# A change to a kernel

A Trainium2 kernel in Tile. Each change is traced through the code before it is run; then its result is given, and at the end why.

## The inputs

From the reference program:

~~~python
D_MODEL = 1024
BATCH = 1
SEQ = 256
DEPTH = 2
ROPE_THETA = 500000.0
ROPE_FRACTION = 4
NORM_EPS = 1e-6
Q_BLOCK = 128
H_A = 4
DH_A = 64
H_B = 4
DK_B = 128
DV_B = 128
CONV_B = 4
CHUNK_B = 64
H_C = 8
Q_LORA_C = 256
KV_LORA_C = 128
NOPE_C = 64
ROPE_C = 32
V_C = 64
H_D = 8
DH_D = 64
DIL_GROUPS = ((128, 1), (512, 4), (2048, 16))
N_DIL = 3
D_BLOCK = 128
N_BRANCH = 4
BRANCH_W = 512
DEEPNORM_ALPHA = (2.0 * DEPTH) ** 0.25
DEEPNORM_BETA = (8.0 * DEPTH) ** -0.25
IN_SPLITS = (
    H_A * 2 * DH_A, H_A * 2 * DH_A, H_A * 2 * DH_A,
    H_B * DK_B, H_B * DK_B, H_B * DV_B, H_B, H_B,
    Q_LORA_C, KV_LORA_C, ROPE_C,
    3 * N_DIL * H_D * DH_D,
    N_BRANCH * BRANCH_W,
    N_BRANCH * D_MODEL,
)
D_IN = sum(IN_SPLITS)
kernel_name = 'hybrid_gated_diff_delta_mla_dilated'
~~~

The reference program's inputs, by name, type and shape:

~~~text
x: float32 [1, 256, 1024]
c: float32 [1, 1024]
positions: int32 [1, 256]
w_ada: float32 [2, 1024, 3072]
b_ada: float32 [2, 3072]
w_in: float32 [2, 1024, 14248]
conv_b: float32 [2, 4, 1536]
a_log: float32 [2, 4]
dt_bias: float32 [2, 4]
out_norm_b: float32 [2, 128]
lambda_q1: float32 [2, 64]
lambda_k1: float32 [2, 64]
lambda_q2: float32 [2, 64]
lambda_k2: float32 [2, 64]
subln_g: float32 [2, 128]
q_norm_c: float32 [2, 256]
w_uq: float32 [2, 256, 768]
kv_norm_c: float32 [2, 128]
w_ukv: float32 [2, 128, 1024]
w_br: float32 [2, 4, 512, 1024]
w_out: float32 [2, 1024, 1024]
ln_g: float32 [2, 1024]
ln_b: float32 [2, 1024]
~~~

## The kernel

This version passes the check below. Parts that the changes do not touch are left out, as marked.

~~~python
import math
from contextlib import ExitStack
import numpy as np
import concourse.bass as bass
import concourse.tile as tile
from concourse import mybir
from concourse._compat import with_exitstack
F32 = mybir.dt.float32
F32R = mybir.dt.float32r
BF16 = mybir.dt.bfloat16
U8 = mybir.dt.uint8
I32 = mybir.dt.int32
# ... lines 13 to 16 left out
P = 128
DM = 1024
S = 256
DEPTH = 2
# ... lines 21 to 23 left out
THETA = 500000.0
LEVELS = (16, 32)
# ... lines 26 to 57 stand in the diff
    for name, n in (("c", 8), ("b_ada", 48), ("conv", 96), ("subln", 2), ("onorm", 2),
                    ("qn", 4), ("kvn", 2), ("lam", 8)):
# ... lines 60 to 63 left out
CF = {}
# ... lines 65 to 79 left out
        lo, hi = CF[name]
# ... lines 81 to 107 left out
def _layout(a):
    f32 = np.float32
    L = DEPTH
    out = {}
    out["x"] = np.ascontiguousarray(a["x"][0].reshape(2, P, DM).transpose(1, 0, 2))
    out["pos"] = np.ascontiguousarray(a["positions"][0].reshape(2, P).T)
    w = a["w_ada"].reshape(L, 4, 2, P, 3, DM)
    cols = [w[..., 0:2, q * UW:(q + 1) * UW].reshape(L, 4, 2, P, 512) for q in range(4)]
# ... lines 116 to 136 stand in the diff
    out["wukv"] = np.ascontiguousarray(w.transpose(0, 3, 1, 2, 4)).reshape(L, 2, P, 512)
    sm = np.zeros((P, NSM), f32)
    def put(name, v):
        lo, hi = SM[name]
        sm[:v.shape[0], lo:hi] = v.reshape(v.shape[0], hi - lo)
    put("c", a["c"][0].reshape(8, P).T)
# ... lines 143 to 160 left out
def kernel_body(ctx: ExitStack, tc: tile.TileContext, d, out, dbg=None, nlayers=DEPTH):
    nc = tc.nc
    V, A, T, G = nc.vector, nc.scalar, nc.tensor, nc.gpsimd
    def pool(name, bufs, **kw):
        return ctx.enter_context(tc.tile_pool(name=name, bufs=bufs, **kw))
    cpool = pool("cpool", 1)
# ... lines 167 to 172 left out
    s2 = pool("s2", 2)
# ... lines 174 to 176 left out
    def slab(which, shape, name):
        free = int(np.prod(shape[1:]))
        assert free <= 512, (name, shape)
        t = slabs[which].tile([P, 512], F32, tag="slab", name=name)[:shape[0], 0:free]
        if len(shape) == 3:
            t = t.rearrange("p (a b) -> p a b", b=shape[2])
        elif len(shape) == 4:
            t = t.rearrange("p (a b c) -> p a b c", b=shape[2], c=shape[3])
        return t
    def bank(which, shape, name):
        return banks[which].tile(shape, F32, tag=which, name=name)
    def fl(a):
        return a.rearrange("p a b -> p (a b)")
# ... lines 190 to 197 left out
    n0 = CF["tri"][0]
    nc.sync.dma_start(cf[:, 0:n0], d["cf"][:, 0:n0])
    def smc(name, i=0, n=1):
        lo = SM[name][0]
        return sm[:, lo + i:lo + i + n]
    def cfc(name, i=0):
        lo = CF[name][0] + i * P
        return cf[:, lo:lo + min(P, CF[name][1] - lo)]
    ident = cfc("ident")
    cb = cpool.tile([P, NCB], BF16, name="cb")
    cu = cpool.tile([P, 2, P], U8, name="cu")
# ... lines 209 to 211 left out
    maskb = cb[:, 1408:1536]
    negh = cpool.tile([P, 16], F32, name="negh")
# ... lines 214 to 221 stand in the diff
        a = V.tensor_scalar(bt, src, bias, None, ALU.add)
        b = G.tensor_tensor(dst, bt, negh[:, 0:n], ALU.pow)
        if mark:
            marks[f"eps{mark}"], marks[f"pow{mark}"] = a, b
    cth = cpool.tile([P, 8], F32, name="cth")
    A.activation(cth, smc("c", 0, 8), AF.Tanh, scale=0.5)
# ... lines 228 to 238 left out
    gateb = [None] * DEPTH
# ... lines 240 to 263 left out
        acc = slab("b", [P, 512], f"ada0{g}")
# ... lines 265 to 272 left out
        acc = slab("b", [P, 512], f"ada{l}{g}")
# ... lines 274 to 287 left out
    rt = {}
    def load_constants():
# ... lines 290 to 328 left out
        for lo, n in ((0, 8), (8, 16)):
            cc = cpool.tile([P, 2, 2, n], F32, name=f"cc{n}")
            ss = cpool.tile([P, 2, 2, n], F32, name=f"ss{n}")
# ... lines 332 to 335 left out
        lo = SM["lam"][0]
# ... lines 337 to 339 left out
        T.matmul(lps, ones, lamp, start=True, stop=True)
        lame = cpool.tile([P, 2, DEPTH], F32, name="lame")
        A.activation(lame, lps.rearrange("p (a b) -> p a b", a=2), AF.Exp)
        V.tensor_tensor(nlam, lame[:, 1, :], lame[:, 0, :], ALU.subtract)
        for l in range(DEPTH):
# ... lines 345 to 357 stand in the diff
        flat = []
        for i in insts:
            flat += i if isinstance(i, (list, tuple)) else [i]
# ... lines 361 to 374 stand in the diff
        mv = tiny.tile([P, 2], F32, tag="bnmv", name=f"bnmv{name}")
        V.bn_aggr(mv, fl(st))
        rs = tiny.tile([P, 1], F32, tag="bnrs", name=f"bnrs{name}")
        rstd(rs, mv[:, 1:2], EPS, 1, "ln", name)
        return mv[:, 0:1], rs
    def normalise(dst, src, t, st, name):
        mu, rs = ln_end(st, name)
        nmr = tiny.tile([P, 1], F32, tag="nmr", name=f"nmr{name}")
        marks[f"nmr{name}"] = V.scalar_tensor_tensor(nmr, mu, -1.0, rs, ALU.mult, ALU.mult)
        for u in range(4):
            A.activation(dst[u][:, t, :], src[u][:, t, :], AF.Identity, scale=rs, bias=nmr)
# ... lines 386 to 392 stand in the diff
        mx = tiny.tile([P, 1], F32, tag="mx", name=f"mx_{name}", bufs=6)
        V.tensor_tensor_reduce(out=dst, in0=sc, in1=mask, scale=-1.0, scalar=3.0e38, op0=ALU.add, op1=ALU.min,
                               accum_out=mx)
        A.activation(dst, dst, AF.Exp, scale=-1.0, bias=mx, accum_out=ssum)
    def pair_scores(lhs, rhs, t, tag, name, nb):
        n = P * (t + 1)
        if nb == 1:
            sc2 = bank("sc", [P, 2, n], f"sc_{name}")
            sc = [sc2[:, m, :] for m in range(2)]
        else:
            sc = [bank("sc", [P, n], f"sc{m}_{name}") for m in range(2)]
        for m in range(2):
            T.matmul(sc[m], lhs(m, t), rhs(m, n), start=True, stop=True)
        pr = slab(tag, [P, 2, n], f"pr_{name}")
        sm_ = tiny.tile([P, 2], F32, tag="smx", name=f"smx_{name}", bufs=6)
        for m in range(2):
            softmax(pr[:, m, :], sm_[:, m:m + 1], sc[m], caus[:, (1 - t) * P:2 * P], f"{name}{m}")
        V.reciprocal(sm_, sm_)
        return pr, sm_
    def causal_transpose(prs, m, tag, name):
        pt = bank("pt", [P, 3, P], f"pt_{name}")
        for i, (t, b) in enumerate(((0, 0), (1, 0), (1, 1))):
            T.transpose(pt[:, i, :], prs[t][:, m, b * P:(b + 1) * P], ident)
        pT = slab(tag, [P, 3, P], f"pT_{name}")
        A.copy(pT, pt)
        return pT
    deferred = []
# ... lines 420 to 465 stand in the diff
            for k in range(nk):
                wh, wl = w[f](k * P, P) if len(w) == 2 else w[0](k * UW + f * P, P)
                T.matmul(ps[:, f, :], wh, hh(k), start=(k == 0), stop=False)
                T.matmul(ps[:, f, :], wh, hl(k), start=False, stop=False)
# ... lines 470 to 490 stand in the diff
    streams = []
    def step_streams():
        for st in list(streams):
            st["credit"] += st["rate"]
            while st["credit"] >= 1.0:
# ... lines 496 to 506 left out
    def start(key, gen):
        st = {"gen": gen, "rate": RATE[key], "credit": 0.0}
        streams.append(st)
        return st
    def finish(st):
        while st in streams:
            advance(st)
    def add(srcs, fn):
# ... lines 515 to 527 stand in the diff
            return L.hl[:, k, :]
        def h_part(ts, ks):
            todo_ = [(k, t) for k in ks for t in ts]
            nt = len(ts)
            acts = []
            for c0 in range(0, len(todo_), 4):
                part = todo_[c0:c0 + 4]
                pt = bank("sc", [P, 4, P], f"hT{l}{ts[0]}{part[0][0]}")
                for i, (k, t) in enumerate(part):
                    T.transpose(pt[:, i, :], L.xn[k // 2][:, t, (k % 2) * P:(k % 2 + 1) * P], ident)
                for i in sorted({k // 2 for k, _ in part}):
                    for j in [j for j in range(0, 4, nt) if part[j][0] // 2 == i]:
                        k = part[j][0]
                        dst = L.hf[i][:, k % 2, ts[0] * P:(ts[-1] + 1) * P]
                        src = pt[:, j:j + nt, :].rearrange("p a b -> p (a b)")
# ... lines 543 to 547 left out
                    sl = (slice(None), slice(2 * i, 2 * i + 2), slice(ts[0] * P, (ts[-1] + 1) * P))
                    marks[f"hl{l}{i}"] = split(L.hh[sl], L.hl[sl], L.hf[i][:, :, sl[2]])
                    acts.append(marks["hi"])
            if l > 0:
                in_order(*acts)
            marks[f"h{l}{ks[0] // 2}"] = acts
        def layer_start(w):
# ... lines 555 to 562 stand in the diff
                xs = load_x(d["x"], "x0")
                L.xn = [slab("b", [P, 2, UW], f"xn{l}{u}") for u in range(4)]
                for t in range(2):
                    st = ln_begin(f"a{l}{t}")
# ... lines 567 to 623 stand in the diff
            def fn(w):
                if u == 0:
                    L.qkv = [[slab("b", [P, 2, 4, 64], f"bT{i}{cc}_{l}") for cc in range(2)] for i in range(3)]
                ps = feat_proj(w, hh, hl, 8, f"b{u}_{l}")
                y = slab("b", [P, 2, S], f"cy{u}_{l}")
                for j in range(2):
                    tl = 2 * u + j
                    wc = lambda tap: smc("conv", (l * 12 + tl) * 4 + tap)
                    A.activation(y[:, j, :], ps[:, j, :], AF.Copy, scale=wc(3))
                    for tap in (2, 1, 0):
                        sh = 3 - tap
                        V.scalar_tensor_tensor(y[:, j, sh:S], ps[:, j, 0:S - sh], wc(tap), y[:, j, sh:S],
                                               ALU.mult, ALU.add)
                th = slab("b", [P, 2, S], f"cth{u}_{l}")
                A.activation(th, y, AF.Tanh, scale=0.5)
                for j in range(2):
                    tl = 2 * u + j
                    for cc in range(2):
                        v_ = lambda a: a[:, j, cc * P:(cc + 1) * P].rearrange("p (c i) -> p c i", i=64)
                        V.scalar_tensor_tensor(L.qkv[tl // 4][cc][:, :, tl % 4, :], v_(th), 1.0, v_(y),
                                               ALU.add, ALU.mult)
                if u == 5:
                    L.sb = start("b", branch_b())
# ... lines 647 to 891 left out
        def do_cq(ps):
            L.pcq = ps
            L.sc = start("c", branch_c())
        def branch_c():
            ps, ckv = L.pcq, L.ckv
# ... lines 897 to 903 stand in the diff
            wukv = [slab("q", [P, 512], f"wukv{b}_{l}") for b in range(2)]
# ... lines 905 to 907 left out
                nc.sync.dma_start(wukv[b], d["wukv"][l, b])
# ... lines 909 to 915 stand in the diff
            rope(kpe, ckv[:, :, 128:160].unsqueeze(2), 1, 16, f"kpe{l}")
            yield
            ptc = bank("pt", [P, 2, S], f"ptc{l}")
            for t in range(2):
                for k in range(2):
                    T.transpose(ptc[:, k, t * P:(t + 1) * P], cns[t][:, k * P:(k + 1) * P], ident)
# ... lines 922 to 968 left out
            for hp in range(4):
                prs = []
                for t in range(2):
                    pr, rs = pair_scores(lambda m, t: qT[hp][:, m, t * P:(t + 1) * P],
# ... lines 973 to 979 left out
                po = bank("pt", [P, S], f"cpo{hp}_{l}")
                hs = lambda m: slice((2 * hp + m) * 64, (2 * hp + m + 1) * 64)
                for m in range(2):
                    T.matmul(po[64 * m:64 * m + 64, :], vC[0][:, hs(m)], fl(pTs[m][:, 0:2, :]), start=True, stop=False)
# ... lines 984 to 1008 stand in the diff
                    V.scalar_tensor_tensor(pr[:, 0, :], pr[:, 0, :], rs[:, 0:1], pr[:, 1, :], ALU.mult, ALU.add)
                    prs.append(pr)
                yield
# ... lines 1012 to 1018 stand in the diff
                for t in range(2):
                    A.copy(oas[t][:, h, :], po[:, t, :])
            for t in range(2):
                oa = oas[t]
                sq = slab("d", [P, 4, P], f"sqa{t}_{l}")
                A.activation(sq, oa, AF.Square, scale=128.0 ** -0.5)
                ra = tiny.tile([P, 4], F32, tag="ra", name=f"ra{t}_{l}")
                V.tensor_reduce(ra, sq, AX.X, ALU.add)
                rstd(ra, ra, EPS, 4, "a")
                V.tensor_tensor(oa, oa, ra.unsqueeze(2).to_broadcast([P, 4, P]), ALU.mult)
            yield
            L.oT[0] = [slab("o", [P, 2, S], f"oT0{i}_{l}") for i in range(2)]
            for t in range(2):
                pt = bank("pt", [P, 4, P], f"aot{t}_{l}")
                for h in range(4):
                    T.transpose(pt[:, h, :], oas[t][:, h, :], ident)
                for i in range(2):
                    A.activation(L.oT[0][i][:, :, t * P:(t + 1) * P], pt[:, 2 * i:2 * i + 2, :], AF.Copy,
# ... lines 1037 to 1061 stand in the diff
                for t in range(2):
                    nm = f"{hv}{hp}{m}{t}_{l}"
                    tt = slice(t, S, 2)
                    sc = bank("sc", [P, 512], f"dsc{nm}")
                    T.matmul(sc[:, 0:256], qkv[0, 0][r, hp, tt], qkv[1, 0][r, hp, :], start=True, stop=True)
# ... lines 1067 to 1069 left out
                    pr = slab("d", [P, 512], f"prd{nm}")
# ... lines 1071 to 1076 left out
            for hp in range(2):
                PTs = []
                for m in range(2):
# ... lines 1080 to 1082 left out
                    for t in range(2):
                        pt = bank("pt", [P, 4, P], f"dpt{hv}{hp}{m}{t}_{l}")
# ... lines 1085 to 1087 left out
                        A.copy(PT[t], pt)
                    PTs.append(PT)
                yield
                po = bank("pt", [P, S], f"dpo{hv}{hp}_{l}")
                for t in range(2):
# ... lines 1093 to 1099 stand in the diff
            bh, bl = [None, None], [None, None]
            mgs = {}
            def do_z(u):
                def fn(w):
                    if u == 0:
                        for st in {0: [L.sa], 1: [L.sb], 2: [L.sc], 3: L.sd}[n]:
                            finish(st)
                    ps = feat_proj(w, hh, hl, 8, f"z{n}{u}_{l}")
                    th = slab("p", [P, 2, S], f"zth{n}{u}_{l}")
                    A.activation(th, ps, AF.Tanh, scale=0.5)
                    V.scalar_tensor_tensor(fl(th), fl(th), 1.0, fl(ps), ALU.add, ALU.mult)
                    V.tensor_tensor(th, th, L.oT[n][u], ALU.mult)
                    bh[u] = slab("p", [P, 2, S], f"bh{n}{u}_{l}").bitcast(F32R)
                    bl[u] = slab("p", [P, 2, S], f"bl{n}{u}_{l}").bitcast(F32R)
# ... lines 1114 to 1155 stand in the diff
                    yield from ada_steps(l_, g)
            L.sada = start("ada", steps())
# ... lines 1158 to 1167 left out
        def do_out(w):
            finish(L.sada)
# ... lines 1170 to 1182 stand in the diff
                L.xn = [slab("b", [P, 2, UW], f"xn{l + 1}{u}") for u in range(4)]
                L.xd = dpool.tile([P, 2, DM], F32, tag="xd", name=f"xd{l + 1}")
# ... lines 1185 to 1203 stand in the diff
                mu, rs = ln_end(st, f"p{l}{t}")
                if more:
                    st = ln_begin(f"a{l + 1}{t}")
                for u in range(4):
# ... lines 1208 to 1210 left out
                    if more:
                        V.bn_stats(st[:, u, :], v_)
                        nc.sync.dma_start(L.xd[:, t, u * UW:(u + 1) * UW], v_)
                    else:
                        nc.sync.dma_start(out[t * P:(t + 1) * P, u * UW:(u + 1) * UW], v_)
                if more:
                    normalise(L.xn, xr, t, st, f"a{l + 1}{t}")
# ... lines 1218 to 1224 stand in the diff
        lay = layer_items(l, lay)
    todo = [i for i, (srcs, _) in enumerate(items) if srcs is not None]
    order = list(todo)
# ... lines 1228 to 1235 left out
    for i, (srcs, fn) in enumerate(items):
        if srcs is not None and i not in ready:
            prefetch(i)
        later = [j for j in order if j > i][:AHEAD]
        while later and i + 1 not in starts and any(j in starts for j in later):
            later.pop()
        after = i == 0 or i + 1 in starts
        if later and not after:
            prefetch(later[-1])
# ... lines 1245 to 1254 stand in the diff
    import concourse.bacc as bacc
    from concourse.bass_utils import run_bass_kernel_spmd
    arrays = _layout({k: np.asarray(v) for k, v in inputs.items()})
    nc = bacc.Bacc("TRN2", target_bir_lowering=False, num_devices=1)
    d = {k: nc.dram_tensor(f"in_{k}", v.shape, mybir.dt.from_np(v.dtype), kind="ExternalInput").ap()
# ... lines 1260 to 1265 left out
~~~

## The check

Each version is built for the chip and then run in the instruction-level simulator with its race detector on. The run must end, and the outputs must be finite and agree with the reference within bounds. A version can fail by a data race, a semaphore race, a deadlock, NaN or inf, wrong values, a read of memory that it has not written, or a refusal by the build. The simulator fills memory that was never written with NaN and refuses most reads of bytes that still belong to an earlier tile. Tile gives a tile its slot at its first write; tiles of one tag take their slots in the order in which the code first writes them, while other ready work may be reordered; a deadlock over slots is found when the kernel is built.

## Change 1, to the kernel above

~~~diff
--- before.py
+++ after.py
@@ -26,32 +26,42 @@
 OFF = dict(qa=0, ka=512, va=1024, qb=1536, kb=2048, vb=2560, beta=3072, decay=3076,
            cq=3080, ckv=3336, kpe=3464, qkvd=3496, z=8104, merge=10152)
 UW = 256
+TW = 512
 SLABS = {"b": 20, "q": 14, "c": 4, "d": 6, "tk": 2, "hf": 4, "p": 8, "o": 6}
 BANKS = {"mm": 3, "b": 2, "sc": 2, "pt": 1}
 W_RAW, W_HI, W_LO = 4, 4, 4
 AHEAD = 2
-HT1 = 3
 FIRST_POOL = (0, 1, 2, 3)
 NEARLY = 4
 EARLY_POOL = (0, 1, 2, 3)
 RATE = {"b": 1.0, "c": 2.0, "a": 1.0, "d": 1.0, "ada": 0.7}
-START_VECTOR = ((0, 0), (1, 0), (1, 1), (3, 1))
 def _unit_columns():
     units, where = [], {}
-    def add(name, start, n, feat):
-        where[name] = len(units)
-        for u in range(0, n, UW):
-            units.append((start + u, min(UW, n - u), feat))
-    add("ckv", OFF["ckv"], 160, False)
-    add("b", OFF["qb"], 1536, True)
-    add("cq", OFF["cq"], 256, False)
-    add("a", OFF["qa"], 1536, False)
-    add("d", OFF["qkvd"], 4608, False)
+    def add(name, ranges, feat=False):
+        where.setdefault(name, []).append(len(units))
+        units.append((ranges, feat))
+    d_ = lambda s, g, hv: (OFF["qkvd"] + ((s * 3 + g) * 2 + hv) * UW, UW)
+    add("first", [(OFF["cq"], 416), (OFF["beta"], 8)])
+    for i in range(3):
+        add("a", [(OFF["qa"] + TW * i, TW)])
+    for i in range(6):
+        add("b", [(OFF["qb"] + UW * i, UW)], True)
+    add("dv", [d_(2, 0, 0), d_(2, 0, 1)])
+    for hv in range(2):
+        for pair in DPAIRS:
+            add(f"d{hv}", [d_(s, g, hv) for s, g in pair])
     for n in range(4):
-        add(f"z{n}", OFF["z"] + 512 * n, 512, True)
-        add(f"m{n}", OFF["merge"] + 1024 * n, 1024, True)
-    return units, where
-UNITS, WHERE = _unit_columns()
+        for i in range(2):
+            add(f"z{n}", [(OFF["z"] + 512 * n + UW * i, UW)], True)
+        for i in range(2):
+            add(f"m{n}", [(OFF["merge"] + 1024 * n + TW * i, TW)])
+    pieces, o = [], 0
+    for ranges, feat in units:
+        pieces.append(range(o, o + (2 if feat else 4)))
+        o += len(pieces[-1])
+    return units, where, pieces
+DPAIRS = (((0, 0), (0, 1)), ((0, 2), (1, 0)), ((1, 1), (1, 2)), ((2, 1), (2, 2)))
+UNITS, WHERE, PIECES = _unit_columns()
 SM = {}
 def _small_layout():
     o = 0
@@ -116,21 +126,20 @@
     cols += [w[..., 2, b * 512:(b + 1) * 512] for b in range(2)]
     out["wada"] = np.ascontiguousarray(np.stack(cols, 1).transpose(0, 1, 2, 4, 3, 5))
     w_in = a["w_in"].reshape(L, 8, P, -1)
-    wi = np.zeros((L, len(UNITS), 2, P, 1024), f32)
-    for u, (c0, n, feat) in enumerate(UNITS):
-        cols = np.zeros((L, 8, P, UW), f32)
-        cols[..., :n] = w_in[..., c0:c0 + n]
-        if u == WHERE["ckv"]:
-            cols[..., n:n + 8] = w_in[..., OFF["beta"]:OFF["beta"] + 8]
+    wi = np.zeros((L, PIECES[-1][-1] + 1, P, 1024), f32)
+    for (ranges, feat), pc in zip(UNITS, PIECES):
+        cols = np.concatenate([w_in[..., c0:c0 + n] for c0, n in ranges], -1)
+        n = cols.shape[-1]
         if feat:
-            wi[:, u] = cols.reshape(L, 8, P, 2, P).transpose(0, 3, 2, 1, 4).reshape(L, 2, P, 1024)
+            wi[:, pc[0]:pc[-1] + 1] = cols.reshape(L, 8, P, 2, P).transpose(0, 3, 2, 1, 4).reshape(L, 2, P, 1024)
         else:
-            wi[:, u] = cols.reshape(L, 2, 4, P, UW).transpose(0, 1, 3, 2, 4).reshape(L, 2, P, 1024)
+            wi[:, pc[0]:pc[-1] + 1, :, 0:2 * n] = (cols.reshape(L, 4, 2, P, n).transpose(0, 1, 3, 2, 4)
+                                                   .reshape(L, 4, P, 2 * n))
     out["win"] = wi
-    w = a["w_br"].reshape(L, 4, 4, P, 4, UW)
-    out["wbr"] = np.ascontiguousarray(w.transpose(0, 1, 4, 3, 2, 5)).reshape(L, 4, 4, P, 1024)
-    w = a["w_out"].reshape(L, 2, 4, P, 4, UW)
-    out["wout"] = np.ascontiguousarray(w.transpose(0, 4, 1, 3, 2, 5)).reshape(L, 4, 2, P, 1024)
+    w = a["w_br"].reshape(L, 4, 2, 2, P, 2, TW)
+    out["wbr"] = np.ascontiguousarray(w.transpose(0, 1, 5, 2, 4, 3, 6)).reshape(L, 4, 2, 2, P, 1024)
+    w = a["w_out"].reshape(L, 4, 2, P, 2, TW)
+    out["wout"] = np.ascontiguousarray(w.transpose(0, 4, 1, 3, 2, 5)).reshape(L, 2, 4, P, 1024)
     w = a["w_uq"].reshape(L, 2, P, 768)
     out["wuq"] = np.ascontiguousarray(w.reshape(L, 2, P, 4, 192).transpose(0, 3, 2, 1, 4))
     w = a["w_ukv"].reshape(L, P, 8, 2, 64)
@@ -214,8 +223,6 @@
     G.memset(negh, -0.5)
     ones = cpool.tile([P, P], F32, name="ones")
     G.memset(ones, 1.0)
-    zero = cpool.tile([P, P], BF16, name="zero")
-    G.memset(zero, 0.0)
     marks = {}
     def rstd(dst, src, bias, n, tag, mark=None):
         bt = tiny.tile([P, n], F32, tag=f"rsb{tag}", name=f"rsb{tag}")
@@ -345,13 +352,13 @@
             li = 0.8 - 0.6 * math.exp(-0.3 * l)
             V.tensor_scalar(nlam[:, l:l + 1], nlam[:, l:l + 1], -li, None, ALU.add)
             V.tensor_scalar(subs[:, l:l + 1], smc("subln", l), 1.0 - li, None, ALU.mult)
-    def rope(dst, src, nh, n, name):
-        cc, ss = rt[n]
-        tmp = s2.tile([P, 2, nh, 2 * n], F32, tag="ropet", name=f"ropet_{name}")
-        ccb = cc.rearrange("p t a n -> p t (a n)").unsqueeze(2).to_broadcast([P, 2, nh, 2 * n])
-        ssb = ss.rearrange("p t a n -> p t (a n)").unsqueeze(2).to_broadcast([P, 2, nh, 2 * n])
-        V.tensor_tensor(tmp[:, :, :, 0:n], src[:, :, :, n:2 * n], ssb[:, :, :, 0:n], ALU.mult)
-        V.tensor_tensor(tmp[:, :, :, n:2 * n], src[:, :, :, 0:n], ssb[:, :, :, n:2 * n], ALU.mult)
+    def rope(dst, src, nh, n, name, t=None):
+        cc, ss = (a.rearrange("p t a n -> p t (a n)") for a in rt[n])
+        shape = [P, 2, nh, 2 * n] if t is None else [P, nh, 2 * n]
+        tmp = s2.tile(shape, F32, tag="ropet", name=f"ropet_{name}")
+        ccb, ssb = ((a.unsqueeze(2) if t is None else a[:, t].unsqueeze(1)).to_broadcast(shape) for a in (cc, ss))
+        V.tensor_tensor(tmp[..., 0:n], src[..., n:2 * n], ssb[..., 0:n], ALU.mult)
+        V.tensor_tensor(tmp[..., n:2 * n], src[..., 0:n], ssb[..., n:2 * n], ALU.mult)
         V.tensor_tensor(dst, src, ccb, ALU.mult)
         V.tensor_tensor(dst, dst, tmp, ALU.add)
     def in_order(*insts):
@@ -361,14 +368,6 @@
         for a, b in zip(flat, flat[1:]):
             tc.add_manual_dep(getattr(b, "ins", b), getattr(a, "ins", a).name, mybir.DependencyInfo(mybir.DependencyClass.NoSync, mybir.DependencyReason.SCHED_ONLY),
                               reason="order of issue")
-    def start_order():
-        m = marks
-        in_order(m["his00"], m["mod00"], m["h00"], m["his10"], m["his20"], m["his30"])
-        in_order(m["acc0"][7], m["los00"], m["hl00"], m["los10"])
-        in_order(m["acc2"][4], m["hl01"], m["acc2"][5])
-        in_order(m["acc3"][7], m["hl03"])
-        in_order(m["q0"][35], m["sum01"], m["q0"][36])
-        in_order(m["q1"][23], m["sum02"], m["q1"][24])
     def ln_begin(name):
         return tiny.tile([P, 4, 6], F32, tag="bnst", name=f"bnst{name}", bufs=3)
     def ln_end(st, name):
@@ -386,7 +385,7 @@
     def split(hi, lo, src, eng=V):
         marks["hi"] = A.copy(hi, src)
         if eng is G:
-            parts = (tuple(v[:, j:j + 512] for v in (lo, src, hi)) for j in range(0, src.shape[-1], 512))
+            parts = (tuple(v[:, j:min(j + 512, v.shape[-1])] for v in (lo, src, hi)) for j in range(0, src.shape[-1], 512))
             return [G.tensor_tensor(a, b, c.bitcast(F32), ALU.subtract) for a, b, c in parts]
         return [V.tensor_tensor(lo, src, hi.bitcast(F32), ALU.subtract)]
     def softmax(dst, ssum, sc, mask, name):
@@ -420,46 +419,62 @@
     def flush():
         while deferred:
             deferred.pop(0)()
+    def flush_but_last():
+        while len(deferred) > 1:
+            deferred.pop(0)()
     def natural(a, k, t):
         return a[:, k, t * P:(t + 1) * P]
     def parity(a, k, t):
         return a[:, k, :].rearrange("p (m t) -> p t m", t=2)[:, t, :]
     def load_w(src, name, place=None, eng=V):
+        n = src.shape[-1]
         w = wraw.tile([P, 1024], F32, tag="wr", name=f"wr{name}")
-        nc.sync.dma_start(w, src)
+        nc.sync.dma_start(w[:, 0:n], src)
         if place is None:
             width = 1024
             hi = [whp.tile([P, 1024], F32R, tag="wh", name=f"wh{name}")]
             lo = [wlp.tile([P, 1024], F32R, tag="wl", name=f"wl{name}")]
         else:
-            width = 512
+            width = n // 2
             hi = [slab(place(), [P, 512], f"wh{name}_{j}").bitcast(F32R) for j in range(2)]
             lo = [slab(place(), [P, 512], f"wl{name}_{j}").bitcast(F32R) for j in range(2)]
         marks[f"lo{name}"], marks[f"hi{name}"] = [], []
         for j, (a, b) in enumerate(zip(hi, lo)):
-            marks[f"lo{name}"] += split(a, b, w[:, j * width:(j + 1) * width], eng)
+            m = min(n, width)
+            marks[f"lo{name}"] += split(a[:, 0:m], b[:, 0:m], w[:, j * width:j * width + m], eng)
             marks[f"hi{name}"].append(marks["hi"])
-        def get(c0, n):
-            return tuple(a[c0 // width][:, c0 % width:c0 % width + n] for a in (hi, lo))
+        def get(c0, m):
+            return tuple(a[c0 // width][:, c0 % width:c0 % width + m] for a in (hi, lo))
         return get
     def spare():
         keys = ["q"] * 14 + ["d"] * 2
         return lambda: keys.pop(0)
-    def token_mm(ps, w, ah, al_, t, ks, first, last):
+    def token_mm(ps, w, ah, al_, t, p, first=False, last=False):
+        n = ps.shape[-1]
         ins = []
-        for k in ks:
-            wh, wl = w[k // 4]((k % 4) * UW, UW)
+        for i in range(2):
+            k = 2 * p + i
+            wh, wl = w[p](i * n, n)
             a, b = ah(k, t), al_(k, t)
-            ins.append(T.matmul(ps, a, wh, start=(k == first), stop=False))
-            ins.append(T.matmul(ps, b, wh, start=False, stop=False))
-            ins.append(T.matmul(ps, a, wl, start=False, stop=(k == last)))
+            ins.append(T.matmul(ps, a, wh, start=(first and i == 0), stop=False))
+            ins.append(T.matmul(ps, a, wl, start=False, stop=False))
+            ins.append(T.matmul(ps, b, wh, start=False, stop=(last and i == 1)))
         return ins
-    def token_proj(w, hh, hl, name, sel=natural):
-        ps = bank("mm", [P, 2, UW], name)
-        for t in range(2):
-            token_mm(ps[:, t, :], w, lambda k, t: sel(hh, k, t), lambda k, t: sel(hl, k, t), t, range(8), 0, 7)
-        flush()
-        return ps
+    SKEW = {4: ((0, 0), (1, 0), (0, 1), (2, 0), (1, 1), (3, 0), (2, 1), (3, 1)),
+            2: ((0, 0), (1, 0), (0, 1), (1, 1))}
+    def token_unit(w, ah, al_, name, done):
+        np_ = len(w)
+        ps = [None, None]
+        for p, t in SKEW[np_]:
+            if p == 0:
+                ps[t] = bank("mm", [P, TW], f"{name}{t}")
+            token_mm(ps[t], w, ah, al_, t, p, p == 0, p == np_ - 1)
+            if (p, t) == (1, 0):
+                flush()
+            if p == np_ - 1:
+                done(t, ps[t])
+                if t == 1:
+                    flush_but_last()
     def feat_proj(w, hh, hl, nk, name):
         ps = bank("mm", [P, 2, S], name)
         for f in range(2):
@@ -470,21 +485,22 @@
                 T.matmul(ps[:, f, :], wl, hh(k), start=False, stop=(k == nk - 1))
         flush()
         return ps
-    def rotated_transpose(dst, ps, scale, name):
-        tk = slab("tk", [P, 2, UW], f"tk{name}")
-        tv = tk.rearrange("p t (h n) -> p t h n", n=64)
-        pv = ps.rearrange("p t (h n) -> p t h n", n=64)
-        A.copy(tv[:, :, :, 16:64], pv[:, :, :, 16:64])
-        rope(tv[:, :, :, 0:16], pv[:, :, :, 0:16], 4, 8, name)
+    def rotated_transpose(dsts, scales, ps, t, name):
+        tk = slab("tk", [P, 8, 64], f"tk{name}")
+        pv = ps.rearrange("p (h n) -> p h n", n=64)
+        A.copy(tk[:, :, 16:64], pv[:, :, 16:64])
+        rope(tk[:, :, 0:16], pv[:, :, 0:16], 8, 8, name, t)
+        tf = fl(tk)
         def rest():
-            pt = bank("mm", [P, 2, S], f"tu_{name}")
-            for pr in range(2):
-                for t in range(2):
-                    T.transpose(pt[:, pr, t * P:(t + 1) * P], tk[:, t, pr * P:(pr + 1) * P], ident)
-            if scale == 1.0:
-                A.copy(dst, pt)
-            else:
-                A.mul(dst, pt, scale)
+            pt = bank("mm", [P, 4, P], f"tu_{name}")
+            for pr in range(4):
+                T.transpose(pt[:, pr, :], tf[:, pr * P:(pr + 1) * P], ident)
+            for j, (dst, scale) in enumerate(zip(dsts, scales)):
+                o, i = dst[:, :, t * P:(t + 1) * P], pt[:, 2 * j:2 * j + 2, :]
+                if scale == 1.0:
+                    A.copy(o, i)
+                else:
+                    A.mul(o, i, scale)
         deferred.append(rest)
     items = []
     starts = []
@@ -515,13 +531,17 @@
         items.append((srcs, fn))
     class Layer:
         pass
-    def first_halves(l):
-        return [d["win"][l, WHERE[n] + i, h] for n, i in (("ckv", 0), ("cq", 0), ("a", 0), ("a", 1)) for h in range(2)]
+    def pieces(l, name, i=0):
+        u = WHERE[name][i]
+        n = 1024 if UNITS[u][1] else 2 * sum(n for _, n in UNITS[u][0])
+        return [d["win"][l, q, :, 0:n] for q in PIECES[u]]
+    def first_pieces(l):
+        return pieces(l, "first") + pieces(l, "a", 0)
     def layer_items(l, prev):
         L = Layer()
         L.oT = {}
         def units(name, i=0):
-            return [d["win"][l, WHERE[name] + i, h] for h in range(2)]
+            return pieces(l, name, i)
         def hh(k):
             return L.hh[:, k, :]
         def hl(k):
@@ -555,8 +575,10 @@
             L.hh = hpool.tile([P, 8, S], F32R, tag="hh", name=f"hh{l}")
             L.hl = hpool.tile([P, 8, S], F32R, tag="hl", name=f"hl{l}")
             L.hf = [slab("hf", [P, 2, S], f"hf{l}{i}") for i in range(4)]
-            names = [("ckv", 0), ("cq", 0), ("a", 0), ("a", 1)]
-            ps = [bank("mm" if i < 3 else "b", [P, 2, UW], f"first{i}_{l}") for i in range(4)]
+            n0 = 424
+            ps = [[None, None], [None, None]]
+            def first_bank(i, t):
+                ps[i][t] = bank("b" if (i, t) == (1, 1) else "mm", [P, (n0, TW)[i]], f"first{i}{t}_{l}")
             ah, al_ = lambda k, t: natural(L.hh, k, t), lambda k, t: natural(L.hl, k, t)
             if prev is None:
                 L.xsrc = d["x"]
@@ -567,57 +589,63 @@
                     for u in range(4):
                         V.bn_stats(st[:, u, :], xs[u][:, t, :])
                     normalise(L.xn, xs, t, st, f"a{l}{t}")
-                for p_ in (a.rearrange("p t (b n) -> p (t b) n", n=P) for a in ps):
-                    T.matmul(p_, zero, zero.unsqueeze(1).to_broadcast([P, 4, P]), start=True, stop=False)
+                for i in range(2):
+                    for t in range(2):
+                        first_bank(i, t)
                 place = spare()
-                w = [[None, None] for _ in range(4)]
-                def load_half(i, h):
-                    nm, j = names[i]
-                    w[i][h] = load_w(units(nm, j)[h], f"s{i}{h}", None if i < 2 else place, V if (i, h) in START_VECTOR else G)
+                w = [[None] * 4 for _ in range(2)]
+                def load_piece(i, q):
+                    w[i][q] = load_w(first_pieces(l)[4 * i + q], f"s{i}{q}", place if q % 2 else None,
+                                     G if i == 0 else V)
                 def quarter(q):
                     ins = []
-                    for i in range(4):
+                    for i in range(2):
                         for t in range(2):
-                            ins += token_mm(ps[i][:, t, :], w[i], ah, al_, t, [2 * q, 2 * q + 1], -1, 7 if t == 1 else -1)
+                            ins += token_mm(ps[i][t], w[i], ah, al_, t, q, q == 0, q == 3)
                     marks[f"q{q}"] = ins
                 first_ada(0)
-                for i in range(4):
-                    load_half(i, 0)
+                for i in range(2):
+                    load_piece(i, 0)
                 h_part([0, 1], [0, 1])
                 first_ada(1)
+                for i in range(2):
+                    load_piece(i, 1)
                 h_part([0, 1], [2, 3])
                 quarter(0)
                 first_ada(2)
-                load_half(0, 1)
-                load_half(1, 1)
+                for i in range(2):
+                    load_piece(i, 2)
                 h_part([0, 1], [4, 5])
                 quarter(1)
                 first_ada(3)
-                load_half(2, 1)
-                load_half(3, 1)
+                for i in range(2):
+                    load_piece(i, 3)
                 h_part([0, 1], [6, 7])
                 quarter(2)
                 quarter(3)
-                start_order()
             else:
                 L.xsrc, L.xn = prev.xd, prev.xn
                 w = prev.early + w
-                w = [w[2 * i:2 * i + 2] for i in range(4)]
+                w = [w[0:4], w[4:8]]
                 h_part([0], range(8))
                 for t in range(2):
-                    for i in range(4):
-                        if t == 0 and i == HT1:
-                            h_part([1], range(8))
-                        token_mm(ps[i][:, t, :], w[i], ah, al_, t, range(8), 0, 7)
+                    for i in range(2):
+                        first_bank(i, t)
+                        for p in range(4):
+                            if (t, i, p) == (0, 1, 2):
+                                h_part([1], range(8))
+                            token_mm(ps[i][t], w[i], ah, al_, t, p, p == 0, p == 3)
             do_ckv(ps[0])
-            do_cq(ps[1])
-            take_a(0, ps[2])
-            take_a(1, ps[3])
+            do_cq(ps[0])
+            take_q = take_a(0)
+            for t in range(2):
+                take_q(t, ps[1][t])
         starts.append(len(items))
-        add(None if prev is None else first_halves(l)[NEARLY:NEARLY + 4], layer_start)
+        add(None if prev is None else first_pieces(l)[NEARLY:NEARLY + 4], layer_start)
         def do_ckv(ps):
             L.ckv = sp.tile([P, 2, 168], F32, tag="ckv", name=f"ckv{l}")
-            A.copy(L.ckv, ps[:, :, 0:168])
+            for t in range(2):
+                A.copy(L.ckv[:, t, :], ps[t][:, 256:424])
             if l == 0:
                 load_constants()
         def do_b(u):
@@ -897,7 +925,7 @@
             cst = tiny.tile([P, 2, 2], F32, tag="cst", name=f"cst{l}")
             for t in range(2):
                 sq = slab("c", [P, 256], f"sqc{t}_{l}")
-                A.activation(sq, ps[:, t, :], AF.Square, scale=1.0 / 16, accum_out=cst[:, 0, t:t + 1])
+                A.activation(sq, ps[t][:, 0:256], AF.Square, scale=1.0 / 16, accum_out=cst[:, 0, t:t + 1])
                 A.activation(sq[:, 0:P], ckv[:, t, 0:P], AF.Square, scale=128.0 ** -0.5, accum_out=cst[:, 1, t:t + 1])
             rstd(fl(cst), fl(cst), EPS, 4, "c")
             wuq = [slab("q", [P, 2, 192], f"wuq{hp}_{l}") for hp in range(4)]
@@ -909,7 +937,7 @@
             cns = []
             for t in range(2):
                 cn = slab("c", [P, 384], f"cn{t}_{l}")
-                V.tensor_scalar(cn[:, 0:256], ps[:, t, :], cst[:, 0, t:t + 1], None, ALU.mult)
+                V.tensor_scalar(cn[:, 0:256], ps[t][:, 0:256], cst[:, 0, t:t + 1], None, ALU.mult)
                 V.tensor_scalar(cn[:, 256:384], ckv[:, t, 0:P], cst[:, 1, t:t + 1], None, ALU.mult)
                 cns.append(cn)
             kpe = s2.tile([P, 2, 1, 32], F32, tag="kpe", name=f"kpe{l}")
@@ -984,25 +1012,28 @@
                 for m in range(2):
                     T.matmul(po[64 * m:64 * m + 64, P:2 * P], vC[1][:, hs(m)], pTs[m][:, 2, :], start=False, stop=True)
                 A.copy(L.oT[2][hp // 2][:, hp % 2, :], po)
-        L.qa, L.ka, L.va = [], [], []
-        def take_a(u, ps):
-            dst = slab("q", [P, 2, S], f"qkva{u}_{l}")
-            (L.qa, L.ka, L.va)[u // 2].append(dst)
-            if u < 4:
-                rotated_transpose(dst, ps, 0.125 if u < 2 else 1.0, f"a{u}_{l}")
-            else:
-                A.copy(dst, ps)
-            if u == 5:
-                L.sa = start("a", branch_a())
-        for u in range(2, 6):
-            add(units("a", u), lambda w, u=u: take_a(u, token_proj(w, L.hh, L.hl, f"a{u}_{l}")))
+        L.qkva = [None] * 3
+        def take_a(u):
+            dst = L.qkva[u] = [slab("q", [P, 2, S] if u < 2 else [P, TW], f"qkva{u}{j}_{l}") for j in range(2)]
+            def done(t, ps):
+                if u < 2:
+                    rotated_transpose(dst, (0.125 if u == 0 else 1.0,) * 2, ps, t, f"a{u}{t}_{l}")
+                else:
+                    A.copy(dst[t], ps)
+                    if t == 1:
+                        L.sa = start("a", branch_a())
+            return done
+        def token_item(name, sel, done):
+            return lambda w: token_unit(w, lambda k, t: sel(L.hh, k, t), lambda k, t: sel(L.hl, k, t), name, done())
+        for u in range(1, 3):
+            add(units("a", u), token_item(f"a{u}_{l}", natural, lambda u=u: take_a(u)))
         def branch_a():
             oas = [slab("q", [P, 4, P], f"oas{t}_{l}") for t in range(2)]
             for h in range(4):
                 prs = []
                 for t in range(2):
-                    pr, rs = pair_scores(lambda m, t: L.qa[h // 2][64 * m:64 * m + 64, h % 2, t * P:(t + 1) * P],
-                                         lambda m, n: L.ka[h // 2][64 * m:64 * m + 64, h % 2, 0:n], t, "d",
+                    pr, rs = pair_scores(lambda m, t: L.qkva[0][h // 2][64 * m:64 * m + 64, h % 2, t * P:(t + 1) * P],
+                                         lambda m, n: L.qkva[1][h // 2][64 * m:64 * m + 64, h % 2, 0:n], t, "d",
                                          f"a{h}{t}_{l}", 2)
                     V.tensor_tensor(rs[:, 1:2], rs[:, 1:2], nlam[:, l:l + 1], ALU.mult)
                     V.tensor_scalar(pr[:, 1, :], pr[:, 1, :], rs[:, 1:2], None, ALU.mult)
@@ -1012,7 +1043,7 @@
                 pT = causal_transpose(prs, 0, "d", f"a{h}_{l}")
                 yield
                 po = bank("pt", [P, 2, P], f"apo{h}_{l}")
-                vh = lambda b: L.va[h // 2][:, b, (h % 2) * P:(h % 2 + 1) * P]
+                vh = lambda b: L.qkva[2][b][:, h * P:(h + 1) * P]
                 T.matmul(po[:, 0, :], pT[:, 0, :], vh(0), start=True, stop=True)
                 T.matmul(po[:, 1, :], pT[:, 1, :], vh(0), start=True, stop=False)
                 T.matmul(po[:, 1, :], pT[:, 2, :], vh(1), start=False, stop=True)
@@ -1037,25 +1068,34 @@
                                  scale=subs[:, l:l + 1])
         L.oT[3] = [None, None]
         L.sd = [None, None]
-        def do_d(hv, s, g, qkv):
-            def fn(w):
-                u = (s * 3 + g) * 2 + hv
-                ps = token_proj(w, L.hh, L.hl, f"d{u}_{l}", sel=parity if s == 2 and g > 0 else natural)
-                dst = qkv[s, g] = slab("q", [P, 2, S], f"dq{u}_{l}")
-                if s == 2:
-                    A.copy(dst, ps)
-                else:
-                    rotated_transpose(dst, ps, 0.125 if s == 0 else 1.0, f"d{u}_{l}")
-                if s == 2 and g == 2:
-                    L.sd[hv] = start("d", branch_d(hv, qkv))
-            return fn
+        def take_v(key, qkv, then):
+            dst = [slab("q", [P, TW], f"dv{key}{t}_{l}") for t in range(2)]
+            qkv[key] = dst
+            def done(t, ps):
+                A.copy(dst[t], ps)
+                if t == 1:
+                    then()
+            return done
+        def take_qk(pair, hv, qkv):
+            dst = [slab("q", [P, 2, S], f"dq{hv}{s}{g}_{l}") for s, g in pair]
+            qkv.update(zip(pair, dst))
+            return lambda t, ps: rotated_transpose(dst, [0.125 if s == 0 else 1.0 for s, _ in pair], ps, t,
+                                                   f"d{hv}{pair[0][0]}{pair[0][1]}{t}_{l}")
         def d_units(hv):
             qkv = {}
-            for s in range(3):
-                for g in range(3):
-                    add(units("d", (s * 3 + g) * 2 + hv), do_d(hv, s, g, qkv))
+            for i, pair in enumerate(DPAIRS[0:3]):
+                add(units(f"d{hv}", i), token_item(f"d{hv}{i}_{l}", natural, lambda pair=pair: take_qk(pair, hv, qkv)))
+            if hv == 0:
+                add(units("dv"), token_item(f"dv_{l}", natural, lambda: take_v("v0", L.v0, lambda: None)))
+            def go():
+                L.sd[hv] = start("d", branch_d(hv, qkv))
+            add(units(f"d{hv}", 3), token_item(f"d{hv}3_{l}", parity, lambda: take_v("v12", qkv, go)))
+        L.v0 = {}
         def branch_d(hv, qkv):
             L.oT[3][hv] = slab("o", [P, 2, S], f"oT3{hv}_{l}")
+            def val(g, kt, f_):
+                c = hv * UW if g == 0 else (g - 1) * UW
+                return (L.v0["v0"] if g == 0 else qkv["v12"])[kt][:, c + f_:c + f_ + 64]
             def scores(hp, m):
                 r = slice(64 * m, 64 * m + 64)
                 prs = []
@@ -1093,7 +1133,7 @@
                     for i, (g, b, kt) in enumerate(((0, 0, 0), (0, 1, 1), (1, 2, t), (2, 3, t))):
                         for m in range(2):
                             f_ = (2 * hp + m) * 64
-                            T.matmul(po[64 * m:64 * m + 64, t * P:(t + 1) * P], qkv[2, g][:, kt, f_:f_ + 64],
+                            T.matmul(po[64 * m:64 * m + 64, t * P:(t + 1) * P], val(g, kt, f_),
                                      PTs[m][t][:, b, :], start=(i == 0), stop=(i == 3))
                 A.copy(L.oT[3][hv][:, hp, :].rearrange("p (m t) -> p m t", t=2), po.rearrange("p (t m) -> p m t", t=2))
         def phase(n, first, last):
@@ -1114,42 +1154,49 @@
                     split(fl(bh[u]), fl(bl[u]), fl(th))
                 return fn
             def do_m(u):
-                def fn(w):
-                    ps = feat_proj(w, hh, hl, 8, f"m{n}{u}_{l}")
-                    mgs[u] = slab("p", [P, 2, S], f"mg{n}{u}_{l}")
-                    A.activation(mgs[u], ps, AF.Tanh, scale=0.5)
-                return fn
+                def done(t, ps):
+                    mgs[u, t] = slab("p", [P, TW], f"mg{n}{u}{t}_{l}")
+                    A.activation(mgs[u, t], ps, AF.Tanh, scale=0.5)
+                return token_item(f"m{n}{u}_{l}", natural, lambda: done)
             def do_br(u):
-                def fn(w):
-                    ps = feat_proj(w, lambda k: bh[k // 2][:, k % 2, :], lambda k: bl[k // 2][:, k % 2, :], 4,
-                                   f"br{n}{u}_{l}")
-                    mg = mgs[u]
+                def done(t, ps):
+                    mg = mgs[u, t]
                     if first:
-                        if u == 0:
-                            L.acc = [slab("hf", [P, 2, S], f"acc{l}{i}") for i in range(4)]
-                        V.scalar_tensor_tensor(fl(L.acc[u]), fl(mg), 1.0, fl(ps), ALU.add, ALU.mult)
+                        if (u, t) == (0, 0):
+                            L.acc = {}
+                        L.acc[u, t] = slab("hf", [P, TW], f"acc{l}{u}{t}")
+                        V.scalar_tensor_tensor(L.acc[u, t], mg, 1.0, ps, ALU.add, ALU.mult)
                     else:
-                        V.scalar_tensor_tensor(fl(mg), fl(mg), 1.0, fl(ps), ALU.add, ALU.mult)
-                        V.tensor_tensor(L.acc[u], L.acc[u], mg, ALU.add)
+                        V.scalar_tensor_tensor(mg, mg, 1.0, ps, ALU.add, ALU.mult)
+                        V.tensor_tensor(L.acc[u, t], L.acc[u, t], mg, ALU.add)
                     if last:
-                        if u == 0:
+                        if (u, t) == (0, 0):
                             keys = ["o"] * 6 + ["c"] * 2
                             part = lambda nm: [slab(keys.pop(0), [P, 2, S], f"{nm}{l}{i}").bitcast(F32R) for i in range(4)]
                             L.mh, L.ml = part("mh"), part("ml")
-                        A.mul(L.mh[u], L.acc[u], 0.25)
-                        V.scalar_tensor_tensor(fl(L.ml[u]), fl(L.acc[u]), 0.25, fl(L.mh[u].bitcast(F32)),
-                                               ALU.mult, ALU.subtract)
-                return fn
+                        deferred.append(lambda: merged_T(u, t))
+                tok = lambda a: lambda k, t: a[k // 2][:, k % 2, t * P:(t + 1) * P]
+                return lambda w: token_unit(w, tok(bh), tok(bl), f"br{n}{u}_{l}", done)
+            def merged_T(u, t):
+                pt = bank("mm", [P, 4, P], f"mT{u}{t}_{l}")
+                for j in range(4):
+                    T.transpose(pt[:, j, :], L.acc[u, t][:, j * P:(j + 1) * P], ident)
+                for j in range(2):
+                    i, ts = 2 * u + j, slice(t * P, (t + 1) * P)
+                    src = pt[:, 2 * j:2 * j + 2, :]
+                    A.mul(L.mh[i][:, :, ts], src, 0.25)
+                    V.scalar_tensor_tensor(L.ml[i][:, :, ts], src, 0.25, L.mh[i][:, :, ts].bitcast(F32),
+                                           ALU.mult, ALU.subtract)
             for u in range(2):
                 add(units(f"z{n}", u), do_z(u))
-            for u in range(4):
+            for u in range(2):
                 add(units(f"m{n}", u), do_m(u))
                 if last and u == 0:
                     add(None, load_out)
-                add([d["wbr"][l, n, u]], do_br(u))
+                add([d["wbr"][l, n, u, p] for p in range(2)], do_br(u))
         def load_out(_):
             place = spare()
-            L.wo = [load_w(d["wout"][l, u, h], f"o{u}{h}_{l}", place) for u in (2, 3) for h in range(2)]
+            L.wo = [load_w(d["wout"][l, 1, p], f"o{p}_{l}", place) for p in range(4)]
         def start_ada(_):
             def steps():
                 for l_, g in [(l, 4), (l, 5)] + [(l + 1, g) for g in range(4) if l + 1 < nlayers]:
@@ -1170,13 +1217,13 @@
             if l + 1 < nlayers:
                 keys = ["p"] * 8 + ["b"] * 4 + ["c"] * 2 + ["tk"] * 2
                 L.early = [load_w(s_, f"early{i}_{l}", lambda: keys.pop(0), G if i in EARLY_POOL else V)
-                           for i, s_ in enumerate(first_halves(l + 1)[0:NEARLY])]
+                           for i, s_ in enumerate(first_pieces(l + 1)[0:NEARLY])]
             lnw = [[slab("b", [P, 512], f"{nm}{b}_{l}") for b in range(2)] for nm in ("lng", "lnb")]
             for i, nm in enumerate(("lng", "lnb")):
                 for b in range(2):
                     nc.sync.dma_start(lnw[i][b], d[nm][l:l + 1, b * 512:(b + 1) * 512].to_broadcast([P, 512]))
             lw = lambda i, u: lnw[i][u // 2][:, (u % 2) * UW:(u % 2 + 1) * UW]
-            wo = [w[0:2], w[2:4], L.wo[0:2], L.wo[2:4]]
+            wo = [w, L.wo]
             xr = L.xr
             more = l + 1 < nlayers
             if more:
@@ -1185,19 +1232,21 @@
             tok = lambda a: lambda k, t: a[k // 2][:, k % 2, t * P:(t + 1) * P]
             ah, al_ = tok(L.mh), tok(L.ml)
             for t in range(2):
-                ps = [None] * 4
-                order = [(u, range(8)) for u in range(4)]
-                if t == 0:
-                    order = [(u, range(6)) for u in range(3)] + [(u, (6, 7)) for u in range(3)] + [(3, range(8))]
+                ps = [None] * 2
+                order = [(0, (0, 1)), (1, (0, 1)), (0, (2, 3)), (1, (2, 3))] if t == 0 else [(0, range(4)), (1, range(4))]
                 st = ln_begin(f"p{l}{t}")
-                for u, ks in order:
+                for u2, ks in order:
                     if ks[0] == 0:
-                        ps[u] = bank("mm" if u < 3 else "b", [P, UW], f"y{u}{t}_{l}")
-                    token_mm(ps[u], wo[u], ah, al_, t, ks, 0, 7)
-                    if ks[-1] == 7:
+                        ps[u2] = bank("mm" if (u2, t) != (1, 1) else "b", [P, TW], f"y{u2}{t}_{l}")
+                    for p in ks:
+                        token_mm(ps[u2], wo[u2], ah, al_, t, p, p == 0, p == 3)
+                    if t == 0 and (u2, ks[0]) == (1, 0):
+                        flush()
+                    for u in (2 * u2, 2 * u2 + 1) if ks[-1] == 3 else ():
                         gy = slab("d", [P, UW], f"gy{u}{t}_{l}")
                         v_ = xr[u][:, t, :]
-                        g0 = V.tensor_tensor(gy, ps[u], gateb[l][u // 2][:, (u % 2) * UW:(u % 2 + 1) * UW], ALU.mult)
+                        sl = slice((u % 2) * UW, (u % 2 + 1) * UW)
+                        g0 = V.tensor_tensor(gy, ps[u2][:, sl], gateb[l][u2][:, sl], ALU.mult)
                         V.scalar_tensor_tensor(v_, v_, ALPHA, gy, ALU.mult, ALU.add)
                         g1 = V.bn_stats(st[:, u, :], v_)
                         marks[f"gy{u}{t}"] = g0, g1
@@ -1218,7 +1267,7 @@
             if more:
                 nm = f"a{l + 1}0"
                 in_order(marks["eps" + nm], *marks["gy01"], marks["nmr" + nm], *marks["gy11"], *marks["gy21"], marks["gy31"][0])
-        add([d["wout"][l, u, h] for u in range(2) for h in range(2)], do_out)
+        add([d["wout"][l, 0, p] for p in range(4)], do_out)
         return L
     lay = None
     for l in range(nlayers):
@@ -1245,10 +1294,6 @@
         fn(ready.pop(i, None))
         if later and after:
             prefetch(later[-1])
-            if i + 1 in starts and i > 0:
-                nm = f"a{starts.index(i + 1)}0"
-                pieces = [marks[f"lo{i + 1}_{j}"] for j in range(4)]
-                in_order(pieces[0], pieces[1], marks[f"pow{nm}"], pieces[2], pieces[3])
         if srcs is not None:
             step_streams()
 def kernel(**inputs):
~~~

### Trace

1. The hunks, in order.
   - Constants and `_unit_columns`: units become up to 512 columns wide, with `PIECES` counts of 2 (feature) or 4 (token). `HT1` and `START_VECTOR` go.
   - `_layout`: `win`, `wbr` and `wout` are repacked.
   - `zero` and its memset go.
   - `rope`: gains a per-`t` form.
   - `start_order` goes; `split` and `load_w` take n below 1024.
   - `token_mm`, `token_unit`, `flush_but_last`: one "mm" bank per token half.
   - `rotated_transpose`: one "tk" slab and one "mm" bank per `t`.
   - `layer_start`: four banks, two units; `do_ckv` and branch c read `ps[t]`.
   - Branch a and d: q/k slabs `[P,2,S]`, v slabs `[P,TW]` per `t`.
   - `do_m`, `do_br`, `merged_T`: token layout, with a transpose into `mh`/`ml`.
   - `do_out`: two banks per `t`, with a flush inside. The tail `in_order` goes.

2. Packing. "first" has ranges `(OFF["cq"], 416)` and `(OFF["beta"], 8)`. From 3080, 416 columns reach 3496, which covers cq 256, ckv 128 and kpe 32. Column 256 starts ckv, and 256:424 is 168 wide, equal to `L.ckv`. The 8 columns are beta and decay. A token unit is `reshape(L, 4, 2, P, n)` with k = 2p + i, and `token_mm` uses `k = 2 * p + i` with `w[p](i * n, n)`. These agree. `DPAIRS` is defined before the call that reads it.

3. `load_w` at n = 848. Unplaced: width 1024, m = 848, and `get(424, 424)` gives hi[0][:, 424:848]. Placed: width 424, j = 1 reads `w[:, 424:848]`, and `get(424, 424)` gives hi[1][:, 0:424]. Pool parts are 0:512 and 512:848, both written. No unwritten column is read. At n = 1024 the split point is 512, matching i * 512.

4. Is `win` read as written? `pieces` gives `2 * sum(n)` columns: 848 or 1024. Feature units keep two pieces of 1024, so `len(w) == 2` still selects `w[f](k * P, P)`. `wbr` transposed (0,1,5,2,4,3,6) is l, n, u, p, P, i, column; `wout` is l, u, p, P, i, column. Both fit their sources.

5. PSUM accumulation after the `zero` seeding goes. Each projection now owns a bank: `start=(first and i == 0)` occurs once per bank. The Trainium skill's PSUM page says `first_mm` clears bits over the whole bank on the quadrants the output touches, which hurts only when two groups are open there at once. Here 424 or 512 fp32 fill at most one bank with one group. `quarter(0)` starts, `quarter(3)` stops. Sound.

6. Weight slabs in layer 0. `place if q % 2` places (0,1), (1,1), (0,3), (1,3): 4 × 4 = 16, matching 14 "q" plus 2 "d". The other four pieces take the four "wh" and four "wl" slots. Early pieces: 4 × 4 = 16 against 8 + 4 + 2 + 2. `load_out`: 16 of 16.

7. Can "mm" close a cycle after `layer_start`? Tiles first00, first01 and first10 take the three slots, first11 takes "b". The first two stay live until branch c reads `ps[t][:, 0:256]`. The following projection takes first10's slot after `tk` is filled; the tu bank then waits for that projection's bank or for branch c. Those reads need "c" slabs, `cst` and `rstd`, none fed by an "mm" tile of a later item. The wuq and wukv loads are not inputs of `cn`. Other ready work may run first, so the slots free. Closed by `V.tensor_scalar(cn[:, 0:256], ps[t][:, 0:256], ...)`.

8. "tk", two slots. a0 t0 and t1 fill both. The next user is a1 t0, reached in `done`. b0's `feat_proj` has already called `flush()`, which runs both readers before a1; in a1, `(p, t) == (1, 0)` calls `flush()` again before `done` at (3,0). In `d` items one deferred rest remains and goes at the same point. No cycle.

9. `rope` per `t`: `a[:, t].unsqueeze(1)` is [P,1,16] broadcast to [P,8,16]; `tmp` is [P,8,16]; source is `pv[..., 0:16]`. Each vector instruction has at most one PSUM input. The four-dimensional form for kpe keeps its shape. Whether the ellipsis index is accepted cannot be read from the printed lines.

10. Branch a's data. `dsts` j gets blocks 2j, 2j+1, so `qkva[0][h // 2][64m.., h % 2]` is head h. Values: `qkva[2][b][:, h * P:...]`, token block b. K's last rest (a1, t1) runs in a2's `flush()`, before the stream advances. For d: (2,1) and (2,2) sit at `(g - 1) * UW` with `parity`; g = 0 at `hv * UW` with `natural`. d02's last rest flushes in dv; for hv 1 it flushes in d13. Every score operand has a writer.

11. "q" slots in the d phase. If d follows a directly, branch a's advance 3 frees two of its six. At v12 the traced live count is 4 + 2 (`oas`) + 6 + 2 + 2 = 16 against 14. Can v12's wait block branch a? Branch a's advance 7 frees two more. Branch d's first step, traced before it, uses only s = 0 and s = 1 slabs, already granted. Values are read only at `po`. So v12 waits, then is granted. The call order of `d_units` and `phase` is left out, so this count is conditional.

12. "d" slots, six, while a and d overlap. If the left-out lines draw PT from "d" and yield per m: PT 2 takes over from prd 2, and the next prd 2 makes 4, beside branch a's two `pr` or its one `pT`. In step a7/d2: 2 + 2, PT 2 takes over from prd, then the next prd fills to 6. In a8, `pT` is first written after the transposes have read `pr`: 5. This is tight but does not exceed six on that alignment.

13. "p" slots, eight: bh and bl for two u are 4, mg (u, t) adds 2 per u, so at most 8 with both u. Each mg dies in its `do_br`. "hf": four acc tiles over four slots, after L.hf's splits.

14. Late binding in `deferred.append(lambda: merged_T(u, t))`? `t` is `done`'s own parameter and `u` is `do_br`'s, so each lambda keeps its pair. Block 4u + 2j + x goes to `L.mh[2u + j][:, x, ts]`, read as `a[k // 2][:, k % 2]`. Scale 0.25 is in both hi and lo. The lo instruction has one PSUM input and one SBUF input.

15. Are mh/ml written before `do_out` reads them? In br1, `flush()` at (1,0) has run u = 0; `flush_but_last()` runs (1,0), leaving (1,1). `do_out` t = 0 first uses p 0 and 1, k 0..3, from mh[0] and mh[1]. The flush after unit 1 writes mT11, then p 2 and 3 read the t = 0 halves. "mm": y00, y10, mT11 fill three; y01 takes mT11's slot. y11 uses "b".

16. Remaining order edges in `do_out`: eps a10, gy01, nmr, gy11, gy21, gy31[0]. gy01 waits on y01, whose slot does not depend on nmr. `marks` names gy{u}{t} are still set for u 0..3. The `lo` and `pow` edges go with their only printed users, and NoSync edges carried no data protection.

17. Prefetch now brings four pieces per item into four "wh" slots. Later pieces wait for earlier matmuls, and those depend on no later weight. The left-out loads of `ada_steps` feed only a later layer and the gates. No cycle appears.

18. Nothing printed fails. The riskiest new access is `do_out` reading mh[2..3], closed by its flush before p = 2; the remaining risk is slot order in "q" and "d" where lines are left out. The forecast is a pass.

Verdict before the run: it passes the check (chance of passing: 69 in 100).

### Result

The version passed the check. It also gave the right result on a Trainium2 chip.

## Why change 1 passed

A near version read memory that it had not written, or went out of bounds:

~~~text
RuntimeError: Attempt to read data for sbuf tensor qkva00_0_612 (id: 132) accessed memory that's potentially conflicting with
  - wls01_1_295 (line 189, id: 73)
~~~

From that version to this one:

~~~diff
--- before.py
+++ after.py
@@ -638,6 +638,7 @@
             do_ckv(ps[0])
             do_cq(ps[0])
+            take_q = take_a(0)
             for t in range(2):
-                take_a(0)(t, ps[1][t])
+                take_q(t, ps[1][t])
         starts.append(len(items))
         add(None if prev is None else first_pieces(l)[NEARLY:NEARLY + 4], layer_start)
~~~

The risk is that the two token halves of one projection land in different slabs. `take_a(u)` allocates as it runs: `dst = L.qkva[u] = [slab("q", [P, 2, S] ...) for j in range(2)]`. The returned `done(t, ps)` makes `rotated_transpose` fill only `dst[:, :, t * P:(t + 1) * P]`. `take_q = take_a(0)` stands before the loop, so both `take_q(t, ps[1][t])` calls fill one pair, 128 columns each. `token_item` does the same with `done()`, evaluated once per unit.

The near version ran `take_a(0)(t, ps[1][t])` in the loop. The first pair got columns 0:128. The second call made a second pair, replaced `L.qkva[0]` and wrote only 128:256. Branch a's query read at t = 0, `L.qkva[0][h // 2][..., t * P:(t + 1) * P]`, then met columns nobody had written. Their bytes still belonged to `wls01_1`, a weight low part placed in the same "q" tag, which is what the message says of `qkva00_0`. The message names the tile and its older owner but not the reading instruction; the query read is the likely one.

The deciding rule comes from the message and the stated check: most reads of bytes still belonging to an earlier tile are refused, and this one was.

The trace in hindsight. No single step decided it. Step 10 came nearest: "Every score operand has a writer" is true, but the step never cites `take_q = take_a(0)`, which makes it true for query columns 0:128 in `qkva[0]`.

Step 17 is false in "four pieces per item": token units bring four, feature units and `wbr` two.

Step 15 credits the wrong flush for u = 0: in item order `m1` stands between `br0` and `br1`, so `merged_T(0, 0)` ran in `br0`'s `flush_but_last()` and `merged_T(0, 1)` in `m1`'s `flush()`, before `br1` began. Its conclusion holds.

Step 18's "closed by its flush before p = 2" covers only the t = 1 halves; for t = 0, `flush_but_last()` in the last `br` unit has already run `merged_T(1, 0)`.

Steps 7, 8, 11, 12 and 17 rested partly on left-out lines. The pass settles that the build finds no slot deadlock and accepts the ellipsis index of step 9. The chip result was right as well.

To carry over. When a projection is split into per-token calls through a closure that allocates its destination, check that the allocating call runs once for all halves, since the consumer reads both halves through one name.
